# A change to a kernel

A Trainium2 kernel in Tile. Each change is traced through the code before it is run; then its result is given, and at the end why.

## The inputs

From the reference program:

~~~python
D_MODEL = 1024
BATCH = 1
SEQ = 256
DEPTH = 1
HEAD_DIM = 64
N_HEADS_MOBA = 8
N_HEADS_SB = 8
MOBA_WIDTH = N_HEADS_MOBA * HEAD_DIM
SB_WIDTH = N_HEADS_SB * HEAD_DIM
N_BRANCHES = 2
IN_WIDTH = 3 * MOBA_WIDTH + 3 * SB_WIDTH + N_BRANCHES * D_MODEL
MOBA_BLOCK = 256
MOBA_TOPK = 3
MOBA_Q_CHUNK = 16
SB_Q_BLOCK = 128
D_FF = 2816
CONV_WIDTH = 3
REL_BUCKETS = 32
REL_MAX_DIST = 128
NORM_EPS = 1e-6
NEG_INF = -1e30
kernel_name = 'hybrid_moba_stickbreaking_convffn_block'
_drawn_inputs = setup_inputs
def setup_inputs(seed: int = 0) -> dict:
    key = jax.random.key(seed)
    ks = jax.random.split(key, 16)
    f32 = jnp.float32
    nrm = lambda k, shp, sc: jax.random.normal(k, shp, f32) * sc
    return {
        'x': nrm(ks[0], (BATCH, SEQ, D_MODEL), 1.0),
        'c': nrm(ks[1], (BATCH, D_MODEL), 1.0),
        'w_ada': nrm(ks[2], (DEPTH, D_MODEL, 6 * D_MODEL), D_MODEL ** -0.5),
        'b_ada': nrm(ks[3], (DEPTH, 6 * D_MODEL), 0.02),
        'g_mix': 1.0 + nrm(ks[4], (DEPTH, D_MODEL), 0.05),
        'w_in': nrm(ks[5], (DEPTH, D_MODEL, IN_WIDTH), D_MODEL ** -0.5),
        'w_br_moba': nrm(ks[6], (DEPTH, MOBA_WIDTH, D_MODEL), MOBA_WIDTH ** -0.5),
        'w_br_sb': nrm(ks[7], (DEPTH, SB_WIDTH, D_MODEL), SB_WIDTH ** -0.5),
        'w_out': nrm(ks[8], (DEPTH, D_MODEL, D_MODEL), D_MODEL ** -0.5),
        'rel_bias': nrm(ks[9], (N_HEADS_MOBA, REL_BUCKETS), 0.5),
        'g_ffn': 1.0 + nrm(ks[10], (DEPTH, D_MODEL), 0.05),
        'w_up': nrm(ks[11], (DEPTH, D_MODEL, 2 * D_FF), D_MODEL ** -0.5),
        'w_conv': nrm(ks[12], (DEPTH, CONV_WIDTH, 2 * D_FF), CONV_WIDTH ** -0.5),
        'b_conv': nrm(ks[13], (DEPTH, 2 * D_FF), 0.02),
        'w_down': nrm(ks[14], (DEPTH, D_FF, D_MODEL), D_FF ** -0.5),
        'g_final': 1.0 + nrm(ks[15], (D_MODEL,), 0.05),
    }
def setup_inputs(seed=0):
    import zlib
    import numpy as np
    out = dict(_drawn_inputs(seed))
    spreads = {}
    factors = {'b_conv': 4.883}
    for name, (base, spread) in spreads.items():
        noise = np.random.default_rng([zlib.crc32(name.encode()), seed]).standard_normal(out[name].shape)
        drawn = base * np.exp(spread * noise) if base else spread * noise
        out[name] = __import__('jax').numpy.asarray(drawn.astype(out[name].dtype))
    for name, factor in factors.items():
        out[name] = (out[name] * factor).astype(out[name].dtype)
    return out
~~~

## The kernel

This version passes the check below. Parts that the changes do not touch are left out, as marked.

~~~python
import math
from contextlib import ExitStack
import concourse.bass as bass
import concourse.tile as tile
from concourse import mybir
from concourse.masks import make_identity
from concourse._compat import with_exitstack
F32 = mybir.dt.float32
F32R = mybir.dt.float32r
AF = mybir.ActivationFunctionType
ALU = mybir.AluOpType
AX = mybir.AxisListType
PSUM = bass.MemoryType.PSUM
DRAM = bass.MemoryType.DRAM
P = 128
D = 1024
KT = D // P
S = 256
NT = S // P
HD = 64
NH = 8
HW = NH * HD
NHP = NH // 2
DFF = 2816
NF = DFF // P
BUCKETS = 32
MAXD = 128
EPS = 1e-6
NEG = -1e30
def bucket_ranges():
    half = BUCKETS // 2
    def bucket(n):
        if n < half:
            return n
        v = half + int(math.log(n / half) / math.log(MAXD / half) * (BUCKETS - half) + 1e-9)
        return min(v, BUCKETS - 1)
# ... lines 37 to 43 left out
def block_kernel(ctx: ExitStack, tc: tile.TileContext, x, c, w_ada, b_ada, g_mix, w_in, w_br_moba,
# ... lines 45 to 48 left out
    w_ada, w_in, w_up, w_down, w_out = w_ada[0], w_in[0], w_up[0], w_down[0], w_out[0]
# ... lines 50 to 52 left out
    const = ctx.enter_context(tc.tile_pool(name="const", bufs=1))
    rawp = ctx.enter_context(tc.tile_pool(name="rawp", bufs=3))
    whp = ctx.enter_context(tc.tile_pool(name="whp", bufs=6))
    wlp = ctx.enter_context(tc.tile_pool(name="wlp", bufs=6))
    adap = ctx.enter_context(tc.tile_pool(name="adap", bufs=2))
    small = ctx.enter_context(tc.tile_pool(name="small", bufs=2))
    mm = ctx.enter_context(tc.tile_pool(name="mm", bufs=3, space=PSUM))
    pp = ctx.enter_context(tc.tile_pool(name="pp", bufs=1, space=PSUM))
    sm = ctx.enter_context(tc.tile_pool(name="sm", bufs=4, space=PSUM))
    dram = ctx.enter_context(tc.tile_pool(name="dram", bufs=1, space=DRAM))
    att_scope = ExitStack()
    att = att_scope.enter_context(tc.tile_pool(name="att", bufs=1))
    aw = att_scope.enter_context(tc.tile_pool(name="aw", bufs=1))
    def bank(pool, name):
        return pool.tile([P, 512], F32, tag="bank", name=name)
    def slot(tag, shape, dtype, name):
        return const.tile(shape, dtype, tag=tag, name=name)
    cr = const.tile([KT, P], F32, name="cr")
# ... lines 71 to 77 left out
    ones = const.tile([P, P], F32, name="ones")
    nc.vector.memset(ones, 1.0)
    neghalf = const.tile([P, 1], F32, name="neghalf")
    nc.vector.memset(neghalf, -0.5)
    ident = const.tile([P, P], F32, name="ident")
    nc.gpsimd.affine_select(ident, ones, pattern=[[1, P]], base=0, channel_multiplier=-1,
                            compare_op=ALU.is_equal, fill=0.0)
    ca = const.tile([P, KT], F32, name="ca")
    ce = const.tile([P, KT], F32, name="ce")
# ... lines 87 to 93 left out
    def warm_up(n):
        for _ in range(n):
            nc.tensor.matmul(warm[:, 0:P], ones, ident, start=True, stop=True)
    warm_up(24)
    def rstd_of(ss, name):
        ms = small.tile([P, 1], F32, tag="ms", name=f"ms_{name}")
        if ss.shape[1] == 2:
            nc.vector.tensor_add(ms, ss[:, 0:1], ss[:, 1:2])
            nc.vector.tensor_scalar(ms, ms, 1.0 / D, EPS, op0=ALU.mult, op1=ALU.add)
        else:
            nc.vector.tensor_scalar(ms, ss, 1.0 / D, EPS, op0=ALU.mult, op1=ALU.add)
        r = small.tile([P, 1], F32, tag="rstd", name=f"rstd_{name}")
        nc.gpsimd.tensor_tensor(r, ms, neghalf, op=ALU.pow)
        return r
    def raw_tile(name):
        return rawp.tile([P, 2048], F32, tag="raw", name=f"raw_{name}")
    def split(t, a, n, name, lo=None):
        wh = whp.tile([P, 1024], F32R, tag="wh", name=f"wh_{name}")
        wl = wlp.tile([P, 1024], F32R, tag="wl", name=f"wl_{name}")
        nc.scalar.copy(wh[:, :n], t[:, a:a + n])
        (lo or nc.vector).tensor_sub(wl[:, :n], t[:, a:a + n], wh[:, :n].bitcast(F32))
        return wh, wl
    def hilo(hi, lo, src_, scale=None):
        if scale is None:
            nc.scalar.copy(hi, src_)
            nc.vector.tensor_sub(lo, src_, hi.bitcast(F32))
        else:
            nc.scalar.activation(hi, src_, AF.Copy, scale=scale)
            nc.vector.scalar_tensor_tensor(lo, src_, scale, hi.bitcast(F32), op0=ALU.mult,
                                           op1=ALU.subtract)
    def tiles(*ts):
        def at(k):
            for t in ts:
                if k < t.shape[1]:
                    return t[:, k, :]
                k -= t.shape[1]
        return at
    def mm3(ps, xh, xl, k, t, wh, wl, c0, first, last):
        sl = slice(t * P, (t + 1) * P)
        n = ps.shape[-1]
        for i, (sx, w) in enumerate(((xh, wh), (xh, wl), (xl, wh))):
            nc.tensor.matmul(ps, sx(k)[:, sl], w[:, c0:c0 + n], start=first and i == 0, stop=last and i == 2)
    LOOK, PAIRS, RAWS = 2, 6, 3
    class Stage:
        def __init__(self, nm, kts, loader, xh, xl, finish, fm=False):
            self.nm, self.kts, self.loader = nm, kts, loader
            self.xh, self.xl, self.finish = xh, xl, finish
            self.fm = fm
            self.ps = [None] * NT
    class Stream:
        def __init__(self):
            self.units, self.raws = [], []
            self.banks, self.four = 0, False
            self.loaded = self.split_ = 0
            self.left, self.w = {}, {}
            self.events = 0
            self.on_pool = ()
        def add(self, st):
            first = len(self.units)
            for k0 in range(0, st.kts, 4):
                n = min(4, st.kts - k0)
                self.raws.append((st, k0, n, len(self.units)))
                for kk in range(0, n, 2):
                    self.left[len(self.units)] = NT
                    self.units.append((st, k0 + kk, len(self.raws) - 1, kk))
            return range(first, len(self.units))
# ... lines 160 to 175 left out
        def raw_done(self):
            return self.units[self.split_][2] if self.split_ < len(self.units) else len(self.raws)
        def bank(self, name):
            self.banks += self.four
            return bank(pp if self.four and self.banks % 4 == 0 else mm, name)
# ... lines 181 to 196 left out
        def mm_fm(self, u, w):
# ... lines 198 to 202 left out
            def product(n, f):
                kk, sx, wi = prods[n]
                nc.tensor.matmul(st.ps[f // 2][:, f % 2 * S:(f % 2 + 1) * S],
                                 wi[:, kk * 512 + f * P:kk * 512 + (f + 1) * P], sx(k0 + kk),
                                 start=first and n == 0 and f % 2 == 0, stop=last and n == 5 and f % 2 == 1)
            for half in range(2):
                if first:
                    st.ps[half] = self.bank(f"ps_{st.nm}_{half}")
                if first or last:
                    for n in range(6):
                        for f in (2 * half, 2 * half + 1):
                            product(n, f)
                else:
                    for n in range(3 * half, 3 * half + 3):
                        for f in range(4):
                            product(n, f)
                self.left[u] -= 1
                if last:
                    tasks.append([0, st.finish(None, (half, st.ps[half]))])
                self.events += 1
                tick()
    pin = tc.keep_in_program_order
    tasks = []
    def tick():
        for task in list(tasks):
            task[0] -= 1
            if task[0] < 0:
                try:
                    task[0] = (next(task[1]) or 1) - 1
                except StopIteration:
                    tasks.remove(task)
    def drain():
        while tasks:
            tick()
    def spawn(gen, delay=0):
        tasks.append([delay, gen])
    stream = Stream()
    def together(us):
        for u in us:
            for t in (None,) if stream.units[u][0].fm else range(NT):
                stream.mm(t, u)
    def staggered(us, lag):
        us = list(us)
        for i in range(len(us) + lag):
            if i >= lag:
                stream.mm(1, us[i - lag])
            if i < len(us):
                stream.mm(0, us[i])
    def columns(wv, c0):
        def loader(dst, k0, n):
            nc.sync.dma_start(dst, wv[k0 * P:(k0 + n) * P, c0:c0 + 512].rearrange("(k p) f -> p k f", p=P))
        return loader
    def norm1(t):
        sq = slot(f"xn{t}", [P, D], F32, f"sq{t}")
        ss = small.tile([P, 1], F32, tag="ss1", name=f"ss1_{t}")
        nc.scalar.activation(sq, xs[t], AF.Square, accum_out=ss)
        r = rstd_of(ss, f"n1_{t}")
        nc.vector.tensor_scalar(xs[t][:, :S], xs[t][:, :S], r, None, op0=ALU.mult)
        return r
    hh = slot("hh", [P, KT, S], F32R, "hh")
    hl = slot("hl", [P, KT, S], F32R, "hl")
    rrow = slot("row2", [NH, 512], F32, "rrow")
    rdram = dram.tile([NH, 512], F32, name="rdram")
    trif = slot("trif", [P, P], F32, "trif")
    def bias_rows():
        nc.gpsimd.memset(rrow, NEG)
        for b, (n0, n1) in bucket_ranges().items():
            n = n1 - n0 + 1
            nc.gpsimd.tensor_copy(rrow[:, 255 - n1:256 - n0], rb[:, b:b + 1].to_broadcast([NH, n]))
        nc.gpsimd.dma_start(rdram, rrow)
        nc.gpsimd.affine_select(trif, ones, pattern=[[-1, P]], base=0, channel_multiplier=1,
                                compare_op=ALU.is_ge, fill=0.0)
    def bias_load():
        nc.gpsimd.dma_start(toep, bass.AP(tensor=rdram.tensor, offset=rdram.offset,
                                          ap=[[1, P], [512, NH], [1, S]]))
        yield 1
    onesr = const.tile([P, P], F32R, name="onesr")
    tri = const.tile([P, P], F32R, name="tri")
    toep = att.tile([P, NH, S], F32, tag="gb", name="toep")
    QA, KA, VA, QB, KB, VB, GA, GB = 0, 512, 1024, 1536, 2048, 2560, 3072, 4096
    M = [8, 0, 0, 0, 0, 0, 0, 0]
    KV, KV0 = [4, 4, 5, 6, 7, 7, 7, 7], [5, 4]
    psqk = [bank(mm if i else pp, f"pA{i}") for i in range(4)]
    psv = [bank(sm, f"pV{t}") for t in range(NT)]
    def ada_slot(j):
        if j % 3 == 2:
            return att.tile([P, 2048], F32, tag="qk01", name=f"ada{j}")
        return slot(("h2h", "h2l")[j % 3], [P, 2048], F32, f"ada{j}")
    def ada_load(j):
        raw = ada_slot(j)
        for i in range(2):
            nc.sync.dma_start(raw[:, i * D:(i + 1) * D].rearrange("p (k f) -> p k f", f=P),
                              w_ada[:, i * D + j * P:i * D + (j + 1) * P].rearrange("(k p) f -> p k f", p=P))
        return raw.rearrange("p (i k f) -> p i k f", i=2, f=P)
    def win_load(j):
        raw = raw_tile(f"wA{j}")
        nc.sync.dma_start(raw[:, :1536], w_in[j * P:(j + 1) * P, QA:QA + 1536])
        return raw
    def kv(j, i):
        return KV0[i] if j == 0 else KV[j]
    def ada_mac(j, wk, acc=None, parts=slice(0, 2)):
        if acc is None:
            acc = small.tile([P, 2, P], F32, tag="acc0", name=f"acc0_{j}")
        a = acc[:, parts, :]
        for k in range(kv(j, parts.start)):
            if k == 0:
                nc.vector.tensor_scalar(a, wk[:, parts, 0, :], ca[:, 0:1], None, op0=ALU.mult)
            else:
                nc.vector.scalar_tensor_tensor(a, wk[:, parts, k, :], ca[:, k:k + 1], a, op0=ALU.mult, op1=ALU.add)
        return acc
    def transposes(j, ps, ts=range(NT)):
        for t in ts:
            nc.tensor.transpose(ps[:, t * P:(t + 1) * P], xs[t][:, j * P:(j + 1) * P], ident)
    def sums(j, ps, wk):
        for i in range(2):
            for k in range(kv(j, i), KT):
                nc.tensor.matmul(ps[:, S + i:S + i + 1], wk[:, i, k, :], ca[:, k:k + 1],
                                 start=i == 0 and k == kv(j, 0), stop=False)
    def acc_sums(j, ps, acc, parts=(0, 1)):
        for i in parts:
            nc.tensor.matmul(ps[:, S + i:S + i + 1], acc[:, i, :], ones[:, 0:1], start=False, stop=i == 1)
    def products(j, wp):
        def qk(n, f):
            nc.tensor.matmul(psqk[f // 2][:, f % 2 * S:(f % 2 + 1) * S], wp[0][n == 2][:, f * P:(f + 1) * P],
                             (hh, hl, hh)[n][:, j, :], start=j == 0 and n == 0 and f % 2 == 0,
                             stop=j == KT - 1 and n == 2 and f % 2 == 1)
        def v(n, t):
            nc.tensor.matmul(psv[t], (hh, hl, hh)[n][:, j, t * P:(t + 1) * P], wp[1][n == 2][:, 0:512],
                             start=j == 0 and n == 0, stop=j == KT - 1 and n == 2)
        if j == KT - 1:
            for b in (0, 2, 1, 3):
                for n in range(3):
                    for f in (2 * b, 2 * b + 1):
                        qk(n, f)
                        yield
            for t in range(NT):
                for n in range(3):
                    v(n, t)
                    yield
            return
        for n in range(3):
            for f in range(KT):
                qk(n, f)
                yield
            for t in range(NT):
                v(n, t)
                yield
    def run(gen, n=None):
        while n is None or n > 0:
            if next(gen, gen) is gen:
                return
            n = None if n is None else n - 1
    def modulated(j, ps):
        ab = small.tile([P, 2], F32, tag="ab", name=f"ab_{j}")
        nc.vector.tensor_scalar(ab[:, 0:1], ps[:, S + 1:S + 2], b1[:, 8 + j:9 + j], gmix[:, j:j + 1],
                                op0=ALU.add, op1=ALU.mult)
        nc.vector.tensor_scalar(ab[:, 1:2], ps[:, S:S + 1], vc[:, j:j + 1], None, op0=ALU.add)
        hf = small.tile([P, 512], F32, tag="hf", name=f"hf_{j}", bufs=3)[:, :S]
        nc.scalar.activation(hf, ps[:, :S], AF.Identity, bias=ab[:, 1:2], scale=ab[:, 0:1])
        nc.scalar.copy(hh[:, j, :], hf)
        return hf
    wks = {0: ada_load(0)}
    vr = const.tile([108, P], F32, name="vr")
    for a, e, v in ((0, 48, b_ada), (48, 56, g_mix), (56, 64, g_ffn), (64, 108, b_conv)):
        nc.sync.dma_start(vr[a:e], v.rearrange("o (r p) -> (o r) p", p=P))
    rb = const.tile([NH, BUCKETS], F32, name="rb")
# ... lines 369 to 379 left out
    vc = const.tile([P, 108], F32, name="vc")
    nc.scalar.copy(vc, vps[:, :108])
    b1 = const.tile([P, 48], F32, name="b1")
# ... lines 383 to 386 left out
    def w_hi(j):
        wh = whp.tile([P, 1024], F32R, tag="wh", name=f"whA{j}"), whp.tile([P, 1024], F32R, tag="wh", name=f"whB{j}")
        for i, a, n in ((0, 0, 512), (0, 512, 512), (1, 0, 512)) if j == 0 else ((0, 0, 1024), (1, 0, 512)):
            nc.scalar.copy(wh[i][:, a:a + n], wws[j][:, i * 1024 + a:i * 1024 + a + n])
            yield wh
    def w_lo(j, wh):
        wl = wlp.tile([P, 1024], F32R, tag="wl", name=f"wlA{j}"), wlp.tile([P, 1024], F32R, tag="wl", name=f"wlB{j}")
        def piece(eng, i, a, n):
            eng.tensor_sub(wl[i][:, a:a + n], wws[j][:, i * 1024 + a:i * 1024 + a + n], wh[i][:, a:a + n].bitcast(F32))
        piece(nc.gpsimd, 1, 0, 512)
        return [(wh[i], wl[i]) for i in range(2)], [lambda: piece(nc.vector, 0, 0, 1024)]
    def h_lo(j, hf):
        (nc.gpsimd if j > 1 else nc.vector).tensor_sub(hl[:, j, :], hf, hh[:, j, :].bitcast(F32))
    def load_on(j):
        if j + 3 < KT:
            wks[j + 3] = ada_load(j + 3)
        if j + 2 < KT:
            wws[j + 2] = win_load(j + 2)
    ps = bank(sm, "h1_0")
# ... lines 406 to 414 left out
    for j in range(KT):
# ... lines 416 to 418 left out
        wp, fill = w_lo(j, wh)
# ... lines 420 to 435 left out
        if j == 3:
            nc.scalar.copy(onesr, ones)
            nc.scalar.copy(tri, trif)
        tick()
    start.close()
    drain()
    def tokens(tp, n, back):
        tp = tp[:, 0:n * P].rearrange("p (a b) -> p a b", a=n)
        return tp[:, :, ::-1] if back else tp
    class QK:
        def __init__(self):
            self.q, self.k = {}, {}
        def place(self, tile_, at, what, pairs, ps, back=False):
            for i, hp in enumerate(pairs):
                getattr(self, what)[hp] = tile_[:, at + i, :], tile_[:, KT // 2 + at + i, :]
            n = len(pairs)
            hilo(*(tile_[:, m:m + n, :].rearrange("p a (b c) -> p (a b) c", c=P) for m in (at, KT // 2 + at)),
                 tokens(ps, 2 * n, back), 0.125 if what == "q" else None)
            yield 1
    def v_operand(nm):
        vh = att.tile([P, NT, HW], F32R, tag="vh", name=f"{nm}h")
        vl = att.tile([P, NT, HW], F32R, tag="vl", name=f"{nm}l")
        def put(t, ps):
            hilo(vh[:, t, :], vl[:, t, :], ps)
            yield 1
        return vh, vl, put
    def pv(ph, pl, vh, vl, hp, oh, ol, nm):
        po = bank(pp, f"po_{nm}")
        o = po.rearrange("p (h s) -> p h s", h=2)
        cols = slice(hp * P, (hp + 1) * P)
        seq = ((vh, ph), (vh, pl), (vl, ph))
        for i, (v, p_) in enumerate(seq):
            nc.tensor.matmul(o, v[:, 0, cols], p_[:, :, 0:S], start=i == 0, stop=False)
# ... lines 469 to 471 left out
        for h in range(2):
            rows = slice(h * HD, (h + 1) * HD)
            hilo(oh[rows, hp, :], ol[rows, hp, :], po[rows, h * S:(h + 1) * S])
    def pair_scores(kind, hp, qk, blocks, nm):
        (qh, ql), (kh, kl) = qk.q[hp], qk.k[hp]
        ps = [bank(sm, f"{nm}_{2 * hp + e}") for e in range(2)]
        for q, k, cs in blocks:
            for i, (q_, k_) in enumerate(((qh, kh), (qh, kl), (ql, kh))):
                for e in range(2):
                    rows = slice(e * HD, (e + 1) * HD)
                    a, b = (q_[rows, q], k_[rows, k]) if kind == "q" else (k_[rows, k], q_[rows, q])
                    nc.tensor.matmul(ps[e][:, cs], a, b, start=i == 0, stop=i == 2)
        return ps
    W = S + P
    parts = (slice(0, S), slice(S, W))
    def pair_tile(tag, nm, dtype=F32):
        return aw.tile([P, 2, W], dtype, tag=tag, name=nm, bufs=2 if tag in ("zs", "ph") else 1)
    def moba_pair(hp, qk, v, oh, ol):
        ps = pair_scores("q", hp, qk, ((slice(P, S), slice(0, S), parts[0]), (slice(0, P), slice(0, P), parts[1])), "s")
        yield 2
        sb = pair_tile("zs", f"sb_{hp}")
        mx = small.tile([P, 4], F32, tag="mx", name=f"mx_{hp}")
        su = small.tile([P, 4], F32, tag="su", name=f"su_{hp}")
        each = [(e, i, cs, slice(2 * e + i, 2 * e + i + 1)) for e in range(2) for i, cs in enumerate(parts)]
        for e, i, cs, m in each:
            nc.vector.tensor_tensor_reduce(sb[:, e, cs], ps[e][:, cs], toep[:, 2 * hp + e, i * P:S], 1.0, NEG, ALU.add,
                                           ALU.max, mx[:, m])
        nc.vector.tensor_scalar(mx, mx, -1.0, None, op0=ALU.mult)
        yield 2
        for e, i, cs, m in each:
            nc.scalar.activation(sb[:, e, cs], sb[:, e, cs], AF.Exp, bias=mx[:, m], accum_out=su[:, m])
        yield 3
        nc.vector.reciprocal(su, su)
        for e, i, cs, m in each:
            nc.gpsimd.tensor_scalar(sb[:, e, cs], sb[:, e, cs], su[:, m], 1.0, op0=ALU.mult, op1=ALU.mult)
        yield 2
        ph, pl = pair_tile("ph", f"ph_{hp}", F32R), pair_tile("pl", f"pl_{hp}", F32R)
        tps = []
        for e in range(2):
            tp = bank(sm, f"pt_{hp}{e}")
            for i, c0 in enumerate((S, 0, P)):
                nc.tensor.transpose(tp[:, i * P:(i + 1) * P], sb[:, e, c0:c0 + P], ident)
            back = tokens(tp, 3, True)
            hi, lo = (x_[:, e, :].rearrange("p (a b) -> p a b", a=3) for x_ in (ph, pl))
            nc.scalar.copy(hi, back)
            tps.append((hi, lo, back))
        yield 2
        for hi, lo, back in tps:
            nc.vector.tensor_sub(lo, back, hi.bitcast(F32))
        yield 2
        heads_done.extend((hp, hp))
        yield from pv(ph, pl, v[0], v[1], hp, oh, ol, f"m{hp}")
    def past(t):
        d = t.rearrange("p e (a b) -> p e a b", b=P)
        for e in range(2):
            x_ = d[:, e, 0:3:2, :]
            nc.gpsimd.affine_select(x_, x_, pattern=[[0, 2], [1, P]], base=0, channel_multiplier=-1,
                                    compare_op=ALU.is_gt, fill=0.0)
    def stick_pair(hp, qk, v, oh, ol):
        z = pair_scores("k", hp, qk, ((slice(0, S), slice(0, P), parts[0]), (slice(P, S), slice(P, S), parts[1])), "z")
        yield 1
        zs = pair_tile("zs", f"zs_{hp}")
        for e in range(2):
            nc.scalar.copy(zs[:, e, :], z[e][:, 0:W])
        t = pair_tile("t", f"t_{hp}")
        nc.scalar.activation(t, zs, AF.Abs)
        nc.scalar.activation(t, t, AF.Exp, scale=-1.0)
        nc.scalar.activation(t, t, AF.Ln, bias=1.0)
        yield 4
        nc.vector.scalar_tensor_tensor(t, zs, 0.0, t, op0=ALU.max, op1=ALU.add)
        past(t)
        kh_, kl_ = pair_tile("kh", f"lkh_{hp}", F32R), pair_tile("kl", f"lkl_{hp}", F32R)
        nc.gpsimd.tensor_scalar(kh_, t, 1.0, 1.0, op0=ALU.mult, op1=ALU.mult)
        yield 3
        nc.vector.tensor_sub(kl_, t, kh_.bitcast(F32))
        yield 3
        cu = [bank(sm, f"cu_{2 * hp + e}")[:, 0:W] for e in range(2)]
        for e in range(2):
            for i, r in enumerate((kl_, kh_)):
                nc.tensor.matmul(cu[e], tri, r[:, e, :], start=i == 0, stop=False)
                nc.tensor.matmul(cu[e][:, P:S], onesr, r[:, e, S:W], start=False, stop=i == 1)
        yield 2
        for e in range(2):
            nc.vector.tensor_sub(zs[:, e, :], zs[:, e, :], cu[e])
        nc.scalar.activation(zs, zs, AF.Exp)
        past(zs)
        ph, pl = pair_tile("ph", f"ah_{hp}", F32R), pair_tile("pl", f"al_{hp}", F32R)
        nc.gpsimd.tensor_scalar(ph, zs, 1.0, 1.0, op0=ALU.mult, op1=ALU.mult)
        yield 4
        nc.vector.tensor_sub(pl, zs, ph.bitcast(F32))
        yield 2
        heads_done.extend((hp, hp))
        yield from pv(ph, pl, v[0], v[1], hp, oh, ol, f"s{hp}")
    def heads(kind, qk, v, oh, ol, starts):
        for hp in range(NHP):
            while stream.events < starts[hp]:
                yield 1
            spawn(kind(hp, qk, v, oh, ol))
    def acc_tile(nm):
        return slot("row2", [P, D], F32, f"acc_{nm}") if nm != "gtf" else ffn.tile([P, D], F32, name="acc_gtf")
    def ada_part(base, nm, starts):
        acc = acc_tile(nm)
        w = []
        def mac(k):
            if k == 0:
                nc.vector.tensor_scalar(acc, w[k], ca[:, 0:1], None, op0=ALU.mult)
            else:
                nc.vector.scalar_tensor_tensor(acc, w[k], ca[:, k:k + 1], acc, op0=ALU.mult, op1=ALU.add)
        for k in range(KT):
            while stream.events < starts[k]:
                yield 1
            w.append(adap.tile([P, D], F32, tag="ada", name=f"ada_{nm}{k}"))
            pin(nc.sync.dma_start(w[k], w_ada[k * P:(k + 1) * P, base:base + D]))
            if k:
                mac(k - 1)
# ... lines 587 to 589 left out
    def bcast_part(base, nm, g, starts, halves):
        nc.gpsimd.dma_start(g[0:1, :], b_ada[:, base:base + D])
        acc = yield from ada_part(base, nm, starts)
        nc.vector.tensor_add(acc[0:1, :], acc[0:1, :], g[0:1, :])
        if halves:
            parts = [adap.tile([P, D], F32R, tag="ada", name=f"bc_{nm}{i}") for i in range(2)]
            hilo(parts[0], parts[1], acc)
        yield 1
        for i in range(2):
            ps = bank(sm, f"bc_{nm}{i}")
            if not halves:
                nc.tensor.matmul(ps, ones, acc[:, i * 512:(i + 1) * 512], start=True, stop=True)
            for n, part in enumerate(parts if halves else ()):
                nc.tensor.matmul(ps, onesr, part[:, i * 512:(i + 1) * 512], start=n == 0, stop=n == 1)
            nc.scalar.copy(g[:, i * 512:(i + 1) * 512], ps)
            yield 1
    gt_m = slot("row1", [P, D], F32, "gt_m")
    ab2 = const.tile([P, 2, KT], F32, name="ab2")
    def modulation(starts):
        yield from bcast_part(2 * D, "gtm", gt_m, starts[0:KT], False)
        for i, nm in enumerate(("shf", "scf")):
            acc = yield from ada_part((3 + i) * D, nm, starts[(i + 1) * KT:])
            yield 3
            ps = bank(sm, f"ps_{nm}")
            for j in range(KT):
                nc.tensor.matmul(ps[:, j:j + 1], acc[:, j * P:(j + 1) * P], ones[:, 0:1], start=True, stop=True)
            if i == 0:
                nc.vector.tensor_add(ab2[:, 1, :], ps[:, :KT], vc[:, 24:32])
            else:
                nc.vector.tensor_add(ab2[:, 0, :], ps[:, :KT], b1[:, 32:40])
                nc.vector.tensor_mul(ab2[:, 0, :], ab2[:, 0, :], gffn)
            yield 1
    gates, done = {}, []
    def gate_put(i):
        def put(t, ps):
            g = i // 2
            if g not in gates:
                gates[g] = att.tile([P, NT, D], F32, tag=("ga", "gb")[g], name=f"gate{g}")
            nc.scalar.copy(gates[g][:, t, i % 2 * 512:(i % 2 + 1) * 512], ps)
            done.append((i, t))
            yield 1
        return put
    def sigmoids():
        while len(heads_done) < 2 * NHP:
            yield 1
        for g in range(2):
            for t in range(NT):
                while (2 * g + 1, t) not in done:
                    yield 1
                pin(nc.scalar.activation(gates[g][:, t, :], gates[g][:, t, :], AF.Sigmoid))
    heads_done = []
    qka, qkb = QK(), QK()
    va, vb = v_operand("va"), None
    ta = [slot(s_, [P, KT, S], F32R, f"{x_}a") for x_, s_ in (("q", "h2h"), ("k", "h2l"))]
    for i in range(2):
        spawn(qka.place(ta[0], 2 * i, "q", (2 * i, 2 * i + 1), psqk[i], True))
        spawn(qka.place(ta[1], 2 * i, "k", (2 * i, 2 * i + 1), psqk[2 + i]))
    for t in range(NT):
        spawn(va[2](t, psv[t]), 2)
    oah, oal = (slot(f"x{i}", [P, NHP, S], F32R, f"oa{i}") for i in range(2))
    obh, obl = (slot(f"xn{i}", [P, NHP, S], F32R, f"ob{i}") for i in range(2))
    def pairs_loader(p0):
        def loader(dst, k0, n):
            for i, c0 in enumerate((QB, KB)):
                nc.sync.dma_start(dst[:, :, i * 256:(i + 1) * 256],
                                  w_in[k0 * P:(k0 + n) * P, c0 + p0 * P:c0 + p0 * P + 256]
                                  .rearrange("(k p) f -> p k f", p=P))
        return loader
    tb = {}
    def pairs_put(p0):
        def put(t, ps):
            if p0 not in tb:
                tb[p0] = (att.tile([P, KT, S], F32R, tag="qk01", name="qk01") if p0 == 0
                          else slot("h2h", [P, KT, S], F32R, "qk23"))
            i, ps = ps
            yield from qkb.place(tb[p0], 2 * i, "qk"[i], (p0, p0 + 1), ps)
        return put
    vbs = []
    def vb_put(t, ps):
        if not vbs:
            vbs.extend(v_operand("vb"))
        yield from vbs[2](t, ps)
    def gate_stage(i):
        return Stage(f"gate{i}", KT, columns(w_in, GA + i * 512), tiles(hh), tiles(hl), gate_put(i))
    front = [Stage("qkb0", KT, pairs_loader(0), tiles(hh), tiles(hl), pairs_put(0), fm=True), gate_stage(0),
             Stage("qkb2", KT, pairs_loader(2), tiles(hh), tiles(hl), pairs_put(2), fm=True),
             Stage("vb", KT, columns(w_in, VB), tiles(hh), tiles(hl), vb_put)] + [gate_stage(i) for i in (1, 2, 3)]
    units = [stream.add(st) for st in front]
    zh = slot("hh", [P, KT, S], F32R, "zh")
    zl = slot("hl", [P, KT, S], F32R, "zl")
    def ya_put(i):
        def put(t, ps):
            g = gates[0][:, t, i * 512:(i + 1) * 512]
            nc.vector.tensor_mul(g, g, ps)
            yield 3
        return put
    def yb_put(i):
        def put(t, ps):
            g0, g1 = (gates[g][:, t, i * 512:(i + 1) * 512] for g in range(2))
            nc.vector.tensor_mul(g1, g1, ps)
            nc.vector.tensor_add(g0, g0, g1)
            if i == 1 and t == 1:
                for tt in range(NT):
                    xr[tt] = slot(f"x{tt}", [P, D], F32, f"xr{tt}")
                    nc.sync.dma_start(xr[tt], x[tt * P:(tt + 1) * P, :])
            yield 3
            tp = bank(sm, f"zt{t}{i}")
            for a in range(4):
                nc.tensor.transpose(tp[:, a * P:(a + 1) * P], g0[:, a * P:(a + 1) * P], ident)
            s4 = slice(4 * i, 4 * i + 4)
            tsl = slice(t * P, (t + 1) * P)
            hilo(zh[:, s4, tsl], zl[:, s4, tsl], tp.rearrange("p (a b) -> p a b", a=4))
        return put
    xr, xn = [None] * NT, [None] * NT
    ss2 = [small.tile([P, 2], F32, tag="ss2", name=f"ss2_{t}") for t in range(NT)]
    h2 = []
    def residual(t, ps, sl, row, ss, e):
        nc.vector.tensor_mul(e, ps, row[:, sl])
        nc.vector.tensor_add(xr[t][:, sl], xr[t][:, sl], e)
        nc.scalar.activation(e, xr[t][:, sl], AF.Square, accum_out=ss)
    def out_put(i):
        def put(t, ps):
            with tc.high_priority(offset=0):
                if i == 0:
                    xn[t] = slot(f"xn{t}", [P, D], F32, f"xn{t}")
                sl = slice(i * 512, (i + 1) * 512)
                residual(t, ps, sl, gt_m, ss2[t][:, i:i + 1], xn[t][:, sl])
            if i == 0:
                return
            if not h2:
                h2.extend(slot(n, [P, KT, S], F32R, f"{n}_") for n in ("h2h", "h2l"))
            with tc.high_priority(offset=200):
                r = rstd_of(ss2[t], f"n2_{t}")
                for half in range(2):
                    sl = slice(half * 512, (half + 1) * 512)
                    nc.vector.tensor_scalar(xn[t][:, sl], xr[t][:, sl], r, None, op0=ALU.mult)
            yield 2
            tsl = slice(t * P, (t + 1) * P)
            tp = []
            for half in range(2):
                tp.append(bank(sm, f"h2t{t}{half}"))
                for a in range(4):
                    j = half * 4 + a
                    with tc.high_priority(offset=400):
                        nc.tensor.transpose(tp[half][:, a * P:(a + 1) * P], xn[t][:, j * P:(j + 1) * P], ident)
            for half in range(2):
                with tc.high_priority(offset=0):
                    hf = small.tile([P, 4, P], F32, tag="hf", name=f"h2f{t}{half}", bufs=3)
                    for a in range(4):
                        j = half * 4 + a
                        s_ = tp[half][:, a * P:(a + 1) * P]
                        if a % 2:
                            nc.vector.tensor_scalar(hf[:, a, :], s_, ab2[:, 0, j:j + 1], ab2[:, 1, j:j + 1],
                                                    op0=ALU.mult, op1=ALU.add)
                        else:
                            nc.scalar.activation(hf[:, a, :], s_, AF.Identity, bias=ab2[:, 1, j:j + 1],
                                                 scale=ab2[:, 0, j:j + 1])
                    s4 = slice(half * 4, half * 4 + 4)
                    hilo(h2[0][:, s4, tsl], h2[1][:, s4, tsl], hf)
        return put
    def h2_at(i):
        return lambda k: h2[i][:, k, :]
    y_units = [stream.add(Stage(f"ya{i}", NHP, columns(w_br_moba, i * 512), tiles(oah), tiles(oal), ya_put(i)))
               for i in range(2)]
    y_units += [stream.add(Stage(f"yb{i}", NHP, columns(w_br_sb, i * 512), tiles(obh), tiles(obl), yb_put(i)))
                for i in range(2)]
    out_units = [stream.add(Stage(f"out{i}", KT, columns(w_out, i * 512), tiles(zh), tiles(zl), out_put(i)))
                 for i in range(2)]
    def up_loader(g):
        def loader(dst, k0, n):
            for part in range(2):
                c0 = part * DFF + g * 256
                nc.sync.dma_start(dst[:, :, part * 256:(part + 1) * 256],
                                  w_up[k0 * P:(k0 + n) * P, c0:c0 + 256].rearrange("(k p) f -> p k f", p=P))
        return loader
    def up_put(g):
        ue, cv = [None] * NT, [None] * 2
        def put(t, ps):
            if t is not None:
                ue[t] = ffn.tile([P, 512], F32, tag="ue", name=f"ue{g}_{t}", bufs=2)
                nc.scalar.copy(ue[t], ps)
                if t == 0:
                    return
                yield 1
            for part in range(2) if t is not None else ps[:1]:
                cv[part] = ct = ffn.tile([P, 2, S], F32, tag="cv", name=f"cv{g}{part}", bufs=4)
                if t is None:
                    tp = ps[1]
                else:
                    tp = bank(sm, f"ut{g}{part}")
                    for b in range(2):
                        for tt in range(NT):
                            nc.tensor.transpose(tp[:, b * S + tt * P:b * S + (tt + 1) * P],
                                                ue[tt][:, part * 256 + b * P:part * 256 + (b + 1) * P], ident)
                for b in range(2):
                    fb = part * NF + 2 * g + b
                    nc.scalar.activation(ct[:, b, :], tp[:, b * S:(b + 1) * S], AF.Identity,
                                         bias=bconv[:, fb:fb + 1], scale=wc[:, 88 + fb:89 + fb])
                yield 1 if t is None else 6
                for b in range(2):
                    fb = part * NF + 2 * g + b
                    for d in (1, 2):
                        nc.vector.scalar_tensor_tensor(ct[:, b, d:], tp[:, b * S:(b + 1) * S - d],
                                                       wc[:, (2 - d) * 44 + fb:(2 - d) * 44 + fb + 1], ct[:, b, d:],
                                                       op0=ALU.mult, op1=ALU.add)
                if part == 0:
                    if t is None:
                        return
                    yield 1
            nc.scalar.activation(cv[1], cv[1], AF.Gelu_apprx_tanh)
            yield 1
            nc.vector.tensor_mul(cv[0], cv[0], cv[1])
            i, k = (0, 2 * g) if 2 * g < KT else (1, 2 * g - KT)
            nc.scalar.copy(ah[i][:, k:k + 2, :], cv[0])
            yield 1
            nc.vector.tensor_sub(al[i][:, k:k + 2, :], cv[0], ah[i][:, k:k + 2, :].bitcast(F32))
        return put
    def stacked(ts):
        def at(k):
            return ts[0][:, k, :] if k < KT else ts[1][:, k - KT, :]
        return at
    ah, al, ss3 = [], [], []
    up_units = [stream.add(Stage(f"up{g}", KT, up_loader(g), h2_at(0), h2_at(1), up_put(g), fm=g > 0))
                for g in range(NF // 2)]
    def down_put(i):
        def put(t, ps):
            n = len(down_parts[i])
            for a, w in down_parts[i]:
                col = pre[t][1]
                e = small.tile([P, 512], F32, tag="hf", name=f"fy{t}{a}", bufs=3)[:, :w]
                residual(t, ps[:, a - i * 512:a - i * 512 + w], slice(a, a + w), gt_f, ss3[t][:, col:col + 1], e)
                first = col == 0
                pre[t][1] += 1
                if first:
                    pre[t][2] = small.tile([P, 3], F32, tag="msx", name=f"ms3_{t}")
                ms = pre[t][2][:, col:col + 1]
                nc.vector.tensor_scalar(ms, ss3[t][:, col:col + 1], 1.0 / D, EPS if first else pre[t][0],
                                        op0=ALU.mult, op1=ALU.add)
                pre[t][0] = ms
            if i == 0:
                yo[t] = slot(f"xn{t}", [P, D], F32, f"yo{t}")
                nc.vector.tensor_mul(yo[t][:, 0:512], xr[t][:, 0:512], gfin[:, 0:512])
                return
            rs = small.tile([P, 1], F32, tag="rstd", name=f"rstd_n3_{t}")
            nc.gpsimd.tensor_tensor(rs, pre[t][0], neghalf, op=ALU.pow)
            nc.scalar.mul(yo[t][:, 0:512], yo[t][:, 0:512], rs)
            nc.sync.dma_start(out[t * P:(t + 1) * P, 0:512], yo[t][:, 0:512])
            nc.vector.scalar_tensor_tensor(yo[t][:, 512:], xr[t][:, 512:], rs, gfin[:, 512:], op0=ALU.mult,
                                           op1=ALU.mult)
            nc.scalar.dma_start(out[t * P:(t + 1) * P, 512:], yo[t][:, 512:])
            yield 1
        return put
    pre = [[None, 0, None] for _ in range(NT)]
    down_parts = [[(0, 512)], [(512, 256), (768, 256)]]
    yo = [None] * NT
    down_units = [stream.add(Stage(f"down{i}", NF, columns(w_down, i * 512), stacked(ah), stacked(al), down_put(i)))
                  for i in range(2)]
    stream.on_pool = up_units[0][0:2]
    spawn(modulation([3 + int(2.5 * i) for i in range(3 * KT)]))
    spawn(heads(moba_pair, qka, va, oah, oal, [5 + 5 * hp for hp in range(NHP)]))
    spawn(heads(stick_pair, qkb, vbs, obh, obl, [25 + 5 * hp for hp in range(NHP)]))
    spawn(sigmoids())
    for us in units:
        together(us)
    together([u for us in y_units[:2] for u in us])
    staggered([u for us in y_units[2:] for u in us], 6)
    stream.four = True
    staggered([u for us in out_units for u in us], 4)
    att_scope.close()
    ffn = ctx.enter_context(tc.tile_pool(name="ffn", bufs=1))
    wcr = [slot("trif", [88, P], F32, "wcr0"), slot("wcr1", [44, P], F32, "wcr1")]
    wcf = w_conv.rearrange("k (r p) -> (k r) p", p=P)
    nc.gpsimd.dma_start(wcr[0], wcf[0:88])
    nc.gpsimd.dma_start(wcr[1], wcf[88:132])
    for l_, n in ((ah, "hh"), (al, "hl")):
        l_.append(slot(n, [P, KT, S], F32R, f"{n}_a0"))
        l_.append(ffn.tile([P, NF - KT, S], F32R, name=f"{n}_a1"))
    staggered(up_units[0], 4)
# ... lines 868 to 870 left out
    wc = const.tile([P, 132], F32, name="wc")
    nc.vector.tensor_copy(wc, wps[:, 0:132])
    gt_f = slot("row2", [P, D], F32, "gt_f")
    e0 = stream.events
    spawn(bcast_part(5 * D, "gtf", gt_f, [e0 + 6 * i for i in range(KT)], True))
    for us in up_units[1:]:
        together(us)
    gfin = slot("row1", [P, D], F32, "gfin")
    nc.gpsimd.dma_start(gfin, bass.AP(tensor=g_final.tensor, offset=g_final.offset, ap=[[0, P], [1, D]]))
    ss3.extend(small.tile([P, 3], F32, tag="ss3", name=f"ss3_{t}") for t in range(NT))
    together(down_units[0])
    staggered(down_units[1], 4)
    drain()
_INS = ['x', 'c', 'w_ada', 'b_ada', 'g_mix', 'w_in', 'w_br_moba', 'w_br_sb', 'w_out', 'rel_bias', 'g_ffn',
        'w_up', 'w_conv', 'b_conv', 'w_down', 'g_final']
_OUTS = [((1, 256, 1024), 'float32')]
def kernel(**inputs):
# ... lines 888 to 894 left out
    for name in _INS:
        a = _np.ascontiguousarray(inputs[name])
        arrays[f"in_{name}_dram"] = a
        args.append(nc.dram_tensor(f"in_{name}_dram", a.shape, _mybir.dt.from_np(a.dtype), kind="ExternalInput").ap())
    for i, (shape, dtype) in enumerate(_OUTS):
        dt = _mybir.dt.from_np(_np.dtype(dtype))
        args.append(nc.dram_tensor(f"out_{i}_dram", shape, dt, kind="ExternalOutput").ap())
    with _tile.TileContext(nc) as tc:
        block_kernel(tc, *args)
    r = _run(nc, [arrays], core_ids=[0])
    got = tuple(r.results[0][f"out_{i}_dram"] for i in range(len(_OUTS)))
    return got[0]
~~~

## The check

Each version is built for the chip and then run in the instruction-level simulator with its race detector on. The run must end, and the outputs must be finite and agree with the reference within bounds. A version can fail by a data race, a semaphore race, a deadlock, NaN or inf, wrong values, a read of memory that it has not written, or a refusal by the build. The simulator fills memory that was never written with NaN and refuses most reads of bytes that still belong to an earlier tile. Tile gives a tile its slot at its first write; tiles of one tag take their slots in the order in which the code first writes them, while other ready work may be reordered; a deadlock over slots is found when the kernel is built. The race detector takes semaphore waits and drains, with what follows from them, as order. Queue order serves between TensorE's matmuls and transposes, except in the row-tile case below; on another engine it does not order a compute instruction's write after an earlier compute instruction's read, whatever the distance. It also counts as data races, when nothing orders them, two engines on one PSUM bank and 32-partition quadrant, reads included; two matmuls from different row tiles of one tiling mode into one bank and quadrant; and two Pool instructions in which different Q7 cores both read or both write the same 16 partitions, the cores being counted from each operand's start partition. A wait on an engine's compute instruction covers its earlier compute instructions. Most reads of SBUF or PSUM bytes last written under another tensor's name are refused, padding included.

## Change 1, to the kernel above

~~~diff
--- before.py
+++ after.py
@@ -286,7 +286,7 @@
     psv = [bank(sm, f"pV{t}") for t in range(NT)]
     def ada_slot(j):
         if j % 3 == 2:
-            return att.tile([P, 2048], F32, tag="qk01", name=f"ada{j}")
+            return att.tile([P, 2048], F32, tag="gc", name=f"ada{j}")
         return slot(("h2h", "h2l")[j % 3], [P, 2048], F32, f"ada{j}")
     def ada_load(j):
         raw = ada_slot(j)
@@ -503,7 +503,7 @@
         yield 3
         nc.vector.reciprocal(su, su)
         for e, i, cs, m in each:
-            nc.gpsimd.tensor_scalar(sb[:, e, cs], sb[:, e, cs], su[:, m], 1.0, op0=ALU.mult, op1=ALU.mult)
+            nc.scalar.activation(sb[:, e, cs], sb[:, e, cs], AF.Copy, scale=su[:, m])
         yield 2
         ph, pl = pair_tile("ph", f"ph_{hp}", F32R), pair_tile("pl", f"pl_{hp}", F32R)
         tps = []
@@ -526,23 +526,26 @@
         for e in range(2):
             x_ = d[:, e, 0:3:2, :]
             nc.gpsimd.affine_select(x_, x_, pattern=[[0, 2], [1, P]], base=0, channel_multiplier=-1,
-                                    compare_op=ALU.is_gt, fill=0.0)
+                                    compare_op=ALU.is_gt, fill=NEG)
     def stick_pair(hp, qk, v, oh, ol):
         z = pair_scores("k", hp, qk, ((slice(0, S), slice(0, P), parts[0]), (slice(P, S), slice(P, S), parts[1])), "z")
         yield 1
         zs = pair_tile("zs", f"zs_{hp}")
         for e in range(2):
             nc.scalar.copy(zs[:, e, :], z[e][:, 0:W])
+        past(zs)
+        yield 2
         t = pair_tile("t", f"t_{hp}")
+        if hp == 0:
+            pin(nc.scalar.preload_act_table_set("natural_log_exp_and_others"))
         nc.scalar.activation(t, zs, AF.Abs)
         nc.scalar.activation(t, t, AF.Exp, scale=-1.0)
         nc.scalar.activation(t, t, AF.Ln, bias=1.0)
-        yield 4
+        yield 3
         nc.vector.scalar_tensor_tensor(t, zs, 0.0, t, op0=ALU.max, op1=ALU.add)
-        past(t)
         kh_, kl_ = pair_tile("kh", f"lkh_{hp}", F32R), pair_tile("kl", f"lkl_{hp}", F32R)
-        nc.gpsimd.tensor_scalar(kh_, t, 1.0, 1.0, op0=ALU.mult, op1=ALU.mult)
-        yield 3
+        nc.scalar.copy(kh_, t)
+        yield 2
         nc.vector.tensor_sub(kl_, t, kh_.bitcast(F32))
         yield 3
         cu = [bank(sm, f"cu_{2 * hp + e}")[:, 0:W] for e in range(2)]
@@ -554,10 +557,9 @@
         for e in range(2):
             nc.vector.tensor_sub(zs[:, e, :], zs[:, e, :], cu[e])
         nc.scalar.activation(zs, zs, AF.Exp)
-        past(zs)
         ph, pl = pair_tile("ph", f"ah_{hp}", F32R), pair_tile("pl", f"al_{hp}", F32R)
-        nc.gpsimd.tensor_scalar(ph, zs, 1.0, 1.0, op0=ALU.mult, op1=ALU.mult)
-        yield 4
+        nc.scalar.copy(ph, zs)
+        yield 3
         nc.vector.tensor_sub(pl, zs, ph.bitcast(F32))
         yield 2
         heads_done.extend((hp, hp))
@@ -619,24 +621,22 @@
                 nc.vector.tensor_add(ab2[:, 0, :], ps[:, :KT], b1[:, 32:40])
                 nc.vector.tensor_mul(ab2[:, 0, :], ab2[:, 0, :], gffn)
             yield 1
-    gates, done = {}, []
+    gates = {}
     def gate_put(i):
         def put(t, ps):
             g = i // 2
             if g not in gates:
-                gates[g] = att.tile([P, NT, D], F32, tag=("ga", "gb")[g], name=f"gate{g}")
-            nc.scalar.copy(gates[g][:, t, i % 2 * 512:(i % 2 + 1) * 512], ps)
-            done.append((i, t))
+                gates[g] = att.tile([P, NT, D], F32, tag=("ga", "gc")[g], name=f"gate{g}")
+            gt = gates[g][:, t, i % 2 * 512:(i % 2 + 1) * 512]
+            if i < 3:
+                nc.scalar.activation(gt, ps, AF.Tanh, scale=0.5)
+            else:
+                nc.scalar.copy(gt, ps)
+                while len(heads_done) < 2 * NHP:
+                    yield 1
+                pin(nc.scalar.activation(gt, gt, AF.Tanh, scale=0.5))
             yield 1
         return put
-    def sigmoids():
-        while len(heads_done) < 2 * NHP:
-            yield 1
-        for g in range(2):
-            for t in range(NT):
-                while (2 * g + 1, t) not in done:
-                    yield 1
-                pin(nc.scalar.activation(gates[g][:, t, :], gates[g][:, t, :], AF.Sigmoid))
     heads_done = []
     qka, qkb = QK(), QK()
     va, vb = v_operand("va"), None
@@ -659,7 +659,7 @@
     def pairs_put(p0):
         def put(t, ps):
             if p0 not in tb:
-                tb[p0] = (att.tile([P, KT, S], F32R, tag="qk01", name="qk01") if p0 == 0
+                tb[p0] = (att.tile([P, KT, S], F32R, tag="gb", name="qk01") if p0 == 0
                           else slot("h2h", [P, KT, S], F32R, "qk23"))
             i, ps = ps
             yield from qkb.place(tb[p0], 2 * i, "qk"[i], (p0, p0 + 1), ps)
@@ -671,22 +671,23 @@
         yield from vbs[2](t, ps)
     def gate_stage(i):
         return Stage(f"gate{i}", KT, columns(w_in, GA + i * 512), tiles(hh), tiles(hl), gate_put(i))
-    front = [Stage("qkb0", KT, pairs_loader(0), tiles(hh), tiles(hl), pairs_put(0), fm=True), gate_stage(0),
-             Stage("qkb2", KT, pairs_loader(2), tiles(hh), tiles(hl), pairs_put(2), fm=True),
-             Stage("vb", KT, columns(w_in, VB), tiles(hh), tiles(hl), vb_put)] + [gate_stage(i) for i in (1, 2, 3)]
+    front = [gate_stage(i) for i in range(3)] + [
+        Stage("qkb0", KT, pairs_loader(0), tiles(hh), tiles(hl), pairs_put(0), fm=True),
+        Stage("qkb2", KT, pairs_loader(2), tiles(hh), tiles(hl), pairs_put(2), fm=True),
+        Stage("vb", KT, columns(w_in, VB), tiles(hh), tiles(hl), vb_put), gate_stage(3)]
     units = [stream.add(st) for st in front]
     zh = slot("hh", [P, KT, S], F32R, "zh")
     zl = slot("hl", [P, KT, S], F32R, "zl")
     def ya_put(i):
         def put(t, ps):
             g = gates[0][:, t, i * 512:(i + 1) * 512]
-            nc.vector.tensor_mul(g, g, ps)
+            nc.vector.scalar_tensor_tensor(g, g, 1.0, ps, op0=ALU.add, op1=ALU.mult)
             yield 3
         return put
     def yb_put(i):
         def put(t, ps):
             g0, g1 = (gates[g][:, t, i * 512:(i + 1) * 512] for g in range(2))
-            nc.vector.tensor_mul(g1, g1, ps)
+            nc.vector.scalar_tensor_tensor(g1, g1, 1.0, ps, op0=ALU.add, op1=ALU.mult)
             nc.vector.tensor_add(g0, g0, g1)
             if i == 1 and t == 1:
                 for tt in range(NT):
@@ -698,7 +699,7 @@
                 nc.tensor.transpose(tp[:, a * P:(a + 1) * P], g0[:, a * P:(a + 1) * P], ident)
             s4 = slice(4 * i, 4 * i + 4)
             tsl = slice(t * P, (t + 1) * P)
-            hilo(zh[:, s4, tsl], zl[:, s4, tsl], tp.rearrange("p (a b) -> p a b", a=4))
+            hilo(zh[:, s4, tsl], zl[:, s4, tsl], tp.rearrange("p (a b) -> p a b", a=4), 0.5)
         return put
     xr, xn = [None] * NT, [None] * NT
     ss2 = [small.tile([P, 2], F32, tag="ss2", name=f"ss2_{t}") for t in range(NT)]
@@ -846,9 +847,8 @@
                   for i in range(2)]
     stream.on_pool = up_units[0][0:2]
     spawn(modulation([3 + int(2.5 * i) for i in range(3 * KT)]))
-    spawn(heads(moba_pair, qka, va, oah, oal, [5 + 5 * hp for hp in range(NHP)]))
-    spawn(heads(stick_pair, qkb, vbs, obh, obl, [25 + 5 * hp for hp in range(NHP)]))
-    spawn(sigmoids())
+    spawn(heads(moba_pair, qka, va, oah, oal, [4 + 5 * hp for hp in range(NHP)]))
+    spawn(heads(stick_pair, qkb, vbs, obh, obl, [34, 38, 43, 47]))
     for us in units:
         together(us)
     together([u for us in y_units[:2] for u in us])
~~~

### Trace

1. The diff, hunk by hunk.
   - `ada_slot`: ada2 and ada5 move from att tag "qk01" to "gc".
   - `moba_pair`: softmax scaling of `sb` moves from Pool to an ACT Copy with `scale=su[:, m]`.
   - `past`/`stick_pair`: fill becomes NEG and `past(zs)` moves before Abs. `past(t)` and the later `past(zs)` go. `kh_` and `ph` are written by `nc.scalar.copy`. A table preload is pinned for hp 0, and the yields change.
   - Gates: gate1 moves from "gb" to "gc". Tanh with scale 0.5 replaces Sigmoid, and `sigmoids` and `done` go.
   - `pairs_put`: qk01 moves to tag "gb", which toep uses.
   - `front`: the order becomes gate0, gate1, gate2, qkb0, qkb2, vb, gate3.
   - `ya_put`/`yb_put`: (g+1)*ps, with 0.5 in the final `hilo`.
   - Starts: moba 4+5hp, stick 34, 38, 43, 47.

2. Space in `att`. ada is [P,2048] F32, 8192 bytes per partition; gate is 2*1024*4 = 8192; qk01 and toep are 8*256*4 = 8192. Formerly the tags were ga, gb, qk01, vh, vl; now they are ga, gb, gc, vh, vl. The total does not change.

3. Event clock. A stage of KT=8 has four units, and `self.left` is NT=2 per unit, so 8 events. `mm_fm` shows `self.events += 1` per half; the non-fm `mm` is left out, but the former start 25, just after three stages, agrees with 8. Stages now end at 24 (gate2), 32 (qkb0), 40 (qkb2), 48 (vb), 56 (gate3). A spawned pair runs one tick after its start: moba at 5, 10, 15, 20; stick at 35, 39, 44, 48.

4. Is toep still needed when qk01 takes "gb"? The last toep read is `toep[:, 2 * hp + e, i * P:S]` for hp 3, two ticks after 20, so 22. qk01 is first written in `place` at 31 (q) and 32 (k). All reads are traced first, so Tile orders the write behind them. Do both halves cover what stick reads? q fills rows 0-1 and 4-5, k fills 2-3 and 6-7; hp 0 reads at 35 and hp 1 at 39. For hp 2 and 3, qk23 is placed at 39 and 40, read at 44 and 48. Every `qkb.q[hp]` key exists before its lookup.

5. "gc": ada2 and ada5 are read only in the opening j loop, before `drain()`. gate1 is first written by gate2's Tanh at 23 and 24. The last halves come from gate3 at 55 and 56, before `yb_put` reads them, so no byte carries an ada name at a read.

6. vb against va. moba hp 3 reaches `pv` after yields 2+2+3+2+2+2 = 13, at 33; the vb writes fall at 47 and 48. The first stick `pv` comes after 1+2+3+2+3+2+3+2 = 18, at 53, so `v[0]` is filled by then.

7. Can the closer stick spacing deadlock over slots?
   - "t" (one buffer): t0 is written at 38 and last read at 43; t1 is first written at 42, so its Abs waits for one later-traced subtraction. That subtraction needs only kh0 and kl0, so it can go ahead.
   - "kh": kh1 at 45 waits for cu0's matmuls at 46, which need tri, kh0, kl0 and two sm banks.
   - "zs" (two buffers): zs2 at 45 waits for zs0's last read, `pl` at 51. Meanwhile z2 holds two sm banks.
   - sm order is z0, z1, z2, cu0, z3, cu1. z1's banks are free after zs1's copies, so cu0 takes them; zs0 then finishes, zs2 copies, and z2's pair goes to cu1 while z3 holds the other. cu1 lets zs1 finish, and zs3 follows.
   - pl0 needs moba's pl3 released, at 33. The modulation banks are single and read by a following scalar copy or vector add.
   No cycle forms.

8. The pinned ACT instructions: can they block something an earlier one needs? Taken strictly, gate3's Tanh at 55 stands behind all earlier-traced ACT work. zs3's copy (49) needs `pl1` (55), and kh3's copy (54) needs cu2 (55). The stick tasks precede gate3's task in the list, so both are traced before that Tanh and depend on no later ACT work. The preload at 38 follows zs0's copies, whose slot moba released by 29. The preload call's builder behaviour is not shown, so nothing is concluded from it.

9. Does gate3's loop `while len(heads_done) < 2 * NHP` ever hang? Each pair adds two entries, so the bound 8 is met after four moba pairs, at 33. The loop exits at once at 55. The later Exp of stick pairs may then alternate table sets; that costs time, since the Trainium skill states that a compiler pass places the load before every activation that needs one. The PSUM bank was already freed by `nc.scalar.copy(gt, ps)`.

10. Masking with NEG. Blocks 0 and 2 are the diagonals. For q <= k, zs is -1e30; Abs gives 1e30, Exp with scale -1 gives 0, Ln(0+1) gives 0, and max(zs,0)+0 = 0, as the removed `past(t)` gave. kh and kl are then 0, so the matmuls stay finite. Later -1e30 minus a finite cu passes through Exp to 0, matching the removed second `past(zs)`. No inf - inf or 0*inf arises. Block 1 is written by the copies, so `zs` is whole.

11. The gates. sigmoid(x) = 0.5(1 + tanh(x/2)). Both branches carry (1+tanh)*ps, and the sum is halved in `hilo(..., 0.5)`: hi from Copy with scale 0.5, lo as src*0.5 - hi. The values agree. gate0 and gate1 (i<2) form gates[0], gate2 and gate3 form gates[1], all tanh'd once. `scalar_tensor_tensor(g, g, 1.0, ps, ...)` has one PSUM tensor, within the skill's PSUM rule of at most one for VectorE.

12. ACT operands. `scale=su[:, m]` is a [P,1] pointer, which the skill's ScalarE page allows for an ACTIVATE; `nc.scalar.mul(..., rs)` already takes such a scale. `su` comes from the vector reciprocal, a tracked dependence. `kh_` and `ph` in F32R are written by ACT as `split` writes `wh`, so rounding for the matmul holds. Pool loses work, and both `affine_select` calls start at partition 0, so each Q7 core keeps its own partitions.

13. First trip banks. gate0's first matmul takes an mm slot held by pA1..pA3, while the `place` calls that free them are traced at the first tick. They need only ta slots, whose ada readers are done, so the matmul waits and proceeds.

14. Weighing. No fault is found. The riskiest new access is qk01's write into toep's "gb" slot, closed by the toep read at tick 22 against `place` at 31. What remains is the pinned preload call and the left-out stream lines. The forecast is a pass.

Verdict before the run: it passes the check (chance of passing: 82 in 100).

### Result

The version read memory that it had not written, or went out of bounds.

~~~text
RuntimeError: Attempt to read data for sbuf tensor ob0_772 (id: 113) accessed memory that's potentially conflicting with
  - sq0_172 (line 69, id: 28)
~~~

## Trying a fix

The message refuses a read of ob0 (slot xn0) because bytes there still belong to sq0, which it places at line 69, `slot`'s tile call. `stick_pair` alone writes `obh`. For hp 3, start 47 runs at tick 48; the yields 1+2+3+2+3+2+3+2 put `pv` at tick 66, and its `hilo` no earlier. The ya stages end at event 64, so yb0's second t = 0 unit, k 2 and 3, is traced before tick 66 and reads `obh[:, 3, :]` unwritten. Formerly start 40 and 19 yields gave 60. The last start, 47, set it off. The writes must be traced before yb. A `drain()` there supplies that whatever `pv`'s left-out yield is and keeps the new starts; earlier starts would crowd the pairs. `oah` is safe: its last `pv` is at 33.

~~~diff
--- before.py
+++ after.py
@@ -853,4 +853,5 @@
         together(us)
     together([u for us in y_units[:2] for u in us])
+    drain()
     staggered([u for us in y_units[2:] for u in us], 6)
     stream.four = True
~~~

Every stick pair's `hilo` is now traced before yb reads `obh` and `obl`. The drain ends: the largest modulation start is 3 + 57 = 60, below event 64, gate3 no longer waits, and all heads are spawned. No tile or byte is added. The leftover pairs and modulation take banks that vector or scalar reads free, so a new deadlock is unlikely. A second fault behind this one, or an effect through left-out stream lines, is the remaining risk. Chance of passing: 86 in 100.

The patched version passed the check.

The run confirms that tracing every pending `hilo` before the first yb matmul closes the fault; it was not run on a chip. The patch cures it. That "yb0's second t = 0 unit" precedes tick 66 assumes one event per call of the left-out `mm`, which the try does not say. `drain()` gives up interleaving leftover tasks with yb in the trace. A last start below 43 would gain nothing over 43, because `heads` spawns the pairs in turn and hp 2 waits for event 43.

## Why change 1 failed

The deciding rule comes from the check: most reads of bytes last written under another tensor's name are refused, this matmul's read among them. Tile orders a write behind a read that is traced before it, so such a read takes the slot's old bytes. Before the change the last stick `pv` ran at tick 60, six before the tick of the `mm` call that first reads `obh[:, 3, :]`. From the code, a chip would be harmed too: the matmul consumes squares of x for the last heads (not run).

The trace in hindsight. Step 6 stopped at the first pair: "The first stick `pv` comes after 1+2+3+2+3+2+3+2 = 18, at 53". The same sum from tick 48, which step 3 had already listed for the last pair, was not taken. No step asked which event first reads `obh`, and step 3's clock ended at gate3's 56 and was never carried through ya to yb.

The printed `y_units`, `NHP` = 4 and `staggered`, with step 3's count of one event per `mm` call, give the order whatever yields `pv` contains. Stick hp 3 had moved seven ticks later while its chain shortened by only one, from 19 to 18.

Step 9 counted `heads_done` correctly, but that bound is met by the moba pairs alone and so does not guard the stick outputs. Step 14's "No fault is found" and its choice of toep's slot as the riskiest access are therefore wrong. The patched version leaves that slot as it was and passes.

To carry over. When start counts or yields of hand-scheduled generators change, compute the tick at which the last producer's final write is traced, and compare it with the event of the first consumer that reads that slice.
